# A change to a kernel

A Trainium2 kernel in Tile for eight cores. Each change is traced through the code before it is run; then its result is given, and at the end why.

## The inputs

From the reference program:

~~~python
D_MODEL = 1024
BATCH = 1
SEQ = 1024
DEPTH = 1
D_MIX = D_MODEL
HEAD_DIM = 64
ATTN_WIDTH = D_MIX // 2
CONV_WIDTH = D_MIX - ATTN_WIDTH
N_HEADS = ATTN_WIDTH // HEAD_DIM
N_KV_HEADS = 2
GQA_GROUP = N_HEADS // N_KV_HEADS
KV_WIDTH = N_KV_HEADS * HEAD_DIM
N_CONV_GROUPS = CONV_WIDTH // HEAD_DIM
WINDOW = 128
CONV_K = 3
IN_WIDTH = ATTN_WIDTH + 2 * KV_WIDTH + 3 * CONV_WIDTH
N_KEYS = 128
N_EXPERTS = N_KEYS * N_KEYS
PEER_HEADS = 8
PEER_TOPK = 16
D_KEY = 256
D_HALF = D_KEY // 2
PEER_CHUNK = 128
EPS = 1e-6
NEG = -1e30
kernel_name = "hybrid_swa_sink_shortconv_peer_adaln"
_drawn_inputs = setup_float32
def setup_float32(seed: int = 0) -> dict:
    key = jax.random.key(0)
    ks = jax.random.split(key, 20)
    D = D_MODEL
    f32 = jnp.float32
    return {
        "x": jax.random.normal(ks[0], (BATCH, SEQ, D), f32),
        "c": jax.random.normal(ks[1], (BATCH, D), f32),
        "w_ada": jax.random.normal(ks[2], (D, 6 * D), f32) * D ** -0.5,
        "b_ada": jax.random.normal(ks[3], (6 * D,), f32) * 0.02,
        "norm1_g": 1.0 + 0.02 * jax.random.normal(ks[4], (D,), f32),
        "w_in": jax.random.normal(ks[5], (D, IN_WIDTH), f32) * D ** -0.5,
        "b_in": jax.random.normal(ks[6], (IN_WIDTH,), f32) * 0.02,
        "attn_sinks": jax.random.normal(ks[7], (N_HEADS,), f32) * 0.5,
        "conv_w": jax.random.normal(ks[8], (CONV_K, CONV_WIDTH), f32) * CONV_K ** -0.5,
        "attn_out_g": 1.0 + 0.02 * jax.random.normal(ks[9], (ATTN_WIDTH,), f32),
        "conv_out_g": 1.0 + 0.02 * jax.random.normal(ks[10], (CONV_WIDTH,), f32),
        "w_out": jax.random.normal(ks[11], (D_MIX, D), f32) * D_MIX ** -0.5,
        "b_out": jax.random.normal(ks[12], (D,), f32) * 0.02,
        "norm2_g": 1.0 + 0.02 * jax.random.normal(ks[13], (D,), f32),
        "w_query": jax.random.normal(ks[14], (D, PEER_HEADS * D_KEY), f32) * D ** -0.5,
        "peer_keys1": jax.random.normal(ks[15], (PEER_HEADS, N_KEYS, D_HALF), f32) * D_HALF ** -0.5,
        "peer_keys2": jax.random.normal(ks[16], (PEER_HEADS, N_KEYS, D_HALF), f32) * D_HALF ** -0.5,
        "peer_u": jax.random.normal(ks[17], (N_EXPERTS, D), f32) * D ** -0.5,
        "peer_v": jax.random.normal(ks[18], (N_EXPERTS, D), f32) * PEER_HEADS ** -0.5,
        "final_g": 1.0 + 0.02 * jax.random.normal(ks[19], (D,), f32),
    }
def setup_float32(seed=0):
    import zlib
    import numpy as np
    out = dict(_drawn_inputs(seed))
    spreads = {}
    factors = {'norm1_g': 2.99,
     'b_in': 2.671,
     'attn_sinks': 173.701,
     'attn_out_g': 14.636,
     'conv_out_g': 14.258,
     'b_out': 10.459,
     'norm2_g': 10.682,
     'final_g': 21.519}
    for name, (base, spread) in spreads.items():
        noise = np.random.default_rng([zlib.crc32(name.encode()), seed]).standard_normal(out[name].shape)
        drawn = base * np.exp(spread * noise) if base else spread * noise
        out[name] = __import__('jax').numpy.asarray(drawn.astype(out[name].dtype))
    for name, factor in factors.items():
        out[name] = (out[name] * factor).astype(out[name].dtype)
    return out
def setup_inputs():
    return {k: jnp.asarray(v).astype(jnp.bfloat16) for k, v in setup_float32(0).items()}
~~~

## The kernel

This version passes the check below. Parts that the changes do not touch are left out, as marked.

~~~python
from concourse import mybir
import concourse.bass as bass
BF = mybir.dt.bfloat16
F16 = mybir.dt.float16
F32 = mybir.dt.float32
I32 = mybir.dt.int32
ALU = mybir.AluOpType
ACT = mybir.ActivationFunctionType
AX = mybir.AxisListType
C8 = ("core_a", "core_b", "hbm")
RG = [list(range(8))]
BIG = 1e30
EPS = 1e-6
def input_shard_spec():
    return {
        "w_ada": (None, C8),
        "b_ada": (C8,),
        "w_query": (None, C8),
        "peer_keys1": (C8, None, None),
        "peer_keys2": (C8, None, None),
        "peer_u": (C8, None),
        "peer_v": (C8, None),
    }
class DmaPacer:
    def __init__(self, tc, limit):
        self.tc, self.limit, self.past, self.acked = tc, limit, [], -1
# ... lines 27 to 40 left out
    def after(self, d, other):
        self.tc.add_manual_dep(
            d.ins,
            other.ins.name,
            mybir.DependencyInfo(mybir.DependencyClass.Sync, mybir.DependencyReason.DATA),
            reason="pace",
        )
def kernel(tc, ins, outs):
    nc = tc.nc
    out = outs[0]
    x = ins["x"]
    v, s, g, pe = nc.vector, nc.scalar, nc.gpsimd, nc.tensor
    with (
        tc.sbuf_pool(name="const", bufs=1) as cp,
        tc.sbuf_pool(name="big", bufs=1) as bp_,
        tc.psum_pool(name="ps", bufs=4) as pp,
        tc.tile_pool(name="dram", bufs=1, space=bass.MemoryType.DRAM) as dp,
        tc.manual_schedule(engines={mybir.EngineType.PE, mybir.EngineType.Activation, mybir.EngineType.DVE, mybir.EngineType.Pool, mybir.EngineType.SP}),
    ):
        def pbig(shape, dt=F32):
            return pp.tile(shape, dt, name="pbig", tag="pbig", bufs=4)
        K = 1024
        OFF = dict(
            win=0, xo=36 * K, xp=38 * K, xn=40 * K, hT=44 * K, dgw=161 * K, hall=0, wrecv=16 * K, ya=0,
            wada=48 * K, wout=60 * K, cg=113 * K, z=119 * K, ysq=121 * K, yg=123 * K, junk=76 * K, vt=48 * K,
            wq=149 * K, gt=81 * K, prin=149 * K, recv=95 * K, recv7=111 * K, iota16=89 * K, iota128=85 * K, a1=93 * K, a2=101 * K,
            ug=113 * K,
            unat=81 * K, keysn=153 * K, lsend=154 * K, lrecv=155 * K, wsend=149 * K,
            x1T=161 * K, h2T=165 * K, keyT=167 * K, fg=171 * K + 512, x1r=167 * K + 512,
            xT=109 * K, xb=173 * K, x1=173 * K, dg=177 * K, pr=177 * K, pT=181 * K, qT=185 * K, kT=186 * K, vv=164 * K, mixT=187 * K,
            osq=189 * K, on=191 * K, yc=192 * K, yr=125 * K, x1q=177 * K, xr=179 * K, x1g=183 * K, mg=187 * K,
            qr=36 * K, pk=38 * K, pk2=42 * K, oh0=181 * K, oh1=177 * K,
            t16_0=185 * K, t16_1=185 * K + 512, vl0=186 * K, vl1=186 * K + 512, ii0=187 * K, ii1=187 * K + 512,
            ib0=188 * K, ib1=188 * K + 256, cand=188 * K + 512, cand2=190 * K + 128, t16c=191 * K + 768,
            lists=192 * K + 256, pa0=193 * K, pa1=193 * K + 512, pb0=194 * K, pb1=194 * K + 256, gv=194 * K + 512, lT=161 * K, ltok=156 * K,
            y=181 * K, fjunk=185 * K, yo=187 * K,
        )
        class BP:
            def tile(self, shape, dt, name, bufs=1):
                return bp_.tile(shape, dt, name=name, tag=name, bufs=bufs, offset=OFF[name])
        bp = BP()
        def psm(shape, dt=F32):
            return pp.tile(shape, dt, name="psm", tag="psm", bufs=4)
        def pbig(shape, dt=F32):
            return pp.tile(shape, dt, name="pbig", tag="pbig", bufs=4)
        jmp = cp.tile([128, 128], F32, name="jmp")
        g.iota(jmp[:], pattern=[[1, 128]], base=0, channel_multiplier=-1, allow_small_or_imprecise_dtypes=True)
        epst = cp.tile([128, 1], F32, name="epst")
        g.memset(epst[:], EPS)
        ftab = cp.tile([128, 8], F32, name="ftab")
        g.memset(ftab[:], 0.0)
        g.memset(ftab[:, 0:1], 1.0)
        ada = cp.tile([128, 8, 6], F32, name="ada")
        ada_cc = tc.collective(replica_groups=RG, shared_outs=[ada[:]], sems=1)
        cc_ = ada_cc.__enter__()
        rows0 = cp.tile([14, 128], BF, name="rows0")
        s.dma_start(out=rows0[0:8, :], in_=ins["c"][0, :].rearrange("(k p) -> k p", p=128))
        s.dma_start(out=rows0[8:14, :], in_=ins["b_ada"][:].rearrange("(k p) -> k p", p=128))
        s.preload_act_table_set("natural_log_exp_and_others")
        pace = DmaPacer(tc, 1400 * 1024)
        wada = bp.tile([128, 8, 768], BF, name="wada")
        w_ada_v = ins["w_ada"].rearrange("(k p) n -> p k n", p=128)
        for q in range(4):
            pace(nc.sync, wada[:, 2 * q : 2 * q + 2, :], w_ada_v[:, 2 * q : 2 * q + 2, :])
        pid = nc.sync.partition_id()
        xo = bp.tile([128, 1024], BF, name="xo")
        xp = bp.tile([128, 1024], BF, name="xp")
        nc.sync.dma_start(out=xo[:], in_=x[0, bass.ds(pid * 128, 128), :])
        pace(nc.sync, xp[:], x[0, bass.ds(((pid + 7) % 8) * 128, 128), :])
        flag = cp.tile([128, 1], F32, name="flag")
        nc.sync.dma_start(out=flag[:], in_=ftab[:, bass.ds(pid, 1)])
        rows = cp.tile([62, 128], BF, name="rows")
        def vrow(r0, n, src):
            g.dma_start(out=rows[r0 : r0 + n, :], in_=src)
# ... lines 115 to 124 left out
        win = bp.tile([128, 8, 2304], BF, name="win")
        w_in_v = ins["w_in"].rearrange("(k p) n -> p k n", p=128)
        for q in range(2):
            pace(nc.sync, win[:, 2 * q : 2 * q + 2, 0:512], w_in_v[:, 2 * q : 2 * q + 2, 0:512])
        bv = cp.tile([128, 128], BF, name="bv")
        nc.sync.dma_start(out=bv[:], in_=b_in[640:768].partition_broadcast(128))
        sinks = cp.tile([128, 8], BF, name="sinks")
        nc.sync.dma_start(out=sinks[:], in_=ins["attn_sinks"][:].partition_broadcast(128))
        idb = cp.tile([128, 128], BF, name="idb")
        idh = cp.tile([128, 128], F16, name="idh")
        idf = cp.tile([128, 128], F32, name="idf")
        for t_ in (idb, idh, idf):
            v.tensor_scalar(out=t_[:], in0=jmp[:], scalar1=0.0, scalar2=None, op0=ALU.is_equal)
        onesb = cp.tile([128, 128], BF, name="onesb")
        v.memset(onesb[:], 1.0)
        halfs = cp.tile([128, 128], BF, name="halfs")
# ... lines 141 to 143 left out
        means = cp.tile([128, 128], BF, name="means")
        v.memset(means[:], 1.0 / 1024)
        mask = cp.tile([128, 256], BF, name="mask")
# ... lines 147 to 149 left out
        BANKS = (0, 3, 1, 2)
        def mask_mm(n):
            sp = pbig([128, 2, 256])
            pe.matmul(sp[:], lhsT=idb[:], rhs=mask[:].unsqueeze(1).to_broadcast([128, 2, 256]), start=True, stop=False)
            banks[n] = (4 * (n // 2) + n % 2, sp)
        def rsqrt(out, in_, r=slice(0, 128), bias=epst):
            s.activation(out=out, in_=in_, func=ACT.Ln, bias=bias[r, 0:1])
            s.activation(out=out, in_=out, func=ACT.Exp, scale=-0.5)
        def keep_warm(n, bank=pbig):
            warm = bank([128, 512])
            for _ in range(n):
                pe.matmul(warm[:], lhsT=idb[:], rhs=onesb[:].unsqueeze(1).to_broadcast([128, 4, 128]), start=True, stop=True)
# ... lines 162 to 164 left out
        vc0 = cp.tile([128, 8], F32, name="vc0")
        v.tensor_copy(out=vc0[:], in_=vp0[:, 0:8])
        badab = cp.tile([128, 6], BF, name="badab")
# ... lines 168 to 170 left out
        t1 = cp.tile([128, 8], F32, name="t1")
# ... lines 172 to 174 left out
        sil = cp.tile([128, 8], F16, name="sil")
        v.tensor_tensor(out=sil[:], in0=t1[:], in1=cc, op=ALU.mult)
        ss = cp.tile([128, 2], F32, name="ss")
        rs = cp.tile([128, 2], F32, name="rs")
        xns = []
        ssd = [cp.tile([128, 1], F32, name="ssd%d" % i) for i in range(2)]
        def norm_sq(i, xt):
            junk = bp.tile([128, 1024], BF, name="junk")
            s.activation(out=junk[:, 0:512], in_=xt[:, 0:512], func=ACT.Square, scale=1.0 / 32, accum_out=ss[:, i : i + 1])
            v.tensor_tensor_reduce(
                out=junk[:, 512:], in0=xt[:, 512:], in1=xt[:, 512:], scale=1.0 / 1024, scalar=EPS, op0=ALU.mult, op1=ALU.add, accum_out=ssd[i][:])
        def norm_ln(i):
            s.activation(out=rs[:, i : i + 1], in_=ss[:, i : i + 1], func=ACT.Ln, bias=ssd[i][:, 0:1])
        def norm_exp(i):
            s.activation(out=rs[:, i : i + 1], in_=rs[:, i : i + 1], func=ACT.Exp, scale=-0.5)
        def norm_x(i, xt):
            xn = bp.tile([128, 1024], F16, name="xn", bufs=2)
            v.tensor_scalar(out=xn[:], in0=xt[:], scalar1=rs[:, i : i + 1], scalar2=None, op0=ALU.mult)
            return xn
        hps = [pbig([128, 4, 256], F16) for _ in range(2)]
        def x_transpose(i, xn):
            for k in range(8):
                pe.transpose(hps[k // 4][:, k % 4, 128 * (1 - i) : 256 - 128 * i], xn[:, 128 * k : 128 * k + 128], idh[:])
        aps = psm([128, 6])
        def ada_mm(q):
            if q == 0:
                pe.matmul(aps[:], lhsT=idb[:], rhs=badab[:], start=True, stop=False)
            for k in (2 * q, 2 * q + 1):
                for j in range(6):
                    pe.matmul(aps[:, j : j + 1], lhsT=wada[:, k, 128 * j : 128 * j + 128], rhs=sil[:, k : k + 1], start=False, stop=(k == 7 and j == 5))
# ... lines 205 to 208 left out
        fold = cp.tile([128, 4, 64], BF, name="fold")
        v.memset(fold[:], 0.0)
        same = cp.tile([128, 128], F32, name="same")
        grp = cp.tile([128, 32], F32, name="grp")
        with nc.allow_low_precision(reason="one nonzero term"):
            for c in range(4):
                v.tensor_reduce(
                    out=fold[:, c, c::4], in_=idf[:].rearrange("p (r t) -> p t r", r=8), axis=AX.X, op=ALU.add)
        v.tensor_reduce(out=grp[:], in_=idf[:].rearrange("p (g c) -> p g c", c=4), axis=AX.X, op=ALU.add)
        v.tensor_scalar(
            out=same[:].rearrange("p (g c) -> p g c", c=4), in0=grp[:].unsqueeze(2).to_broadcast([128, 32, 4]),
            scalar1=1.0 / 1024, scalar2=None, op0=ALU.mult)
        amine = cp.tile([128, 6], F32, name="amine")
        v.tensor_copy(out=amine[:], in_=aps[:])
        inc = cc_.remote_dma_broadcast_einops(ada[:], amine[:], remote_sem=cc_.sems[0], repeat="R p k -> S p R k")
        iotab = cp.tile([128, 128], BF, name="iotab")
        sent = g.iota(iotab[:], pattern=[[1, 128]], base=0, channel_multiplier=0, allow_small_or_imprecise_dtypes=True)
        n_before = len(pace.past)
        for q in range(2, 4):
            pace(nc.sync, win[:, 2 * q : 2 * q + 2, 0:512], w_in_v[:, 2 * q : 2 * q + 2, 0:512])
        for q in range(2):
            pace(nc.sync, win[:, 4 * q : 4 * q + 4, 512:768], w_in_v[:, 4 * q : 4 * q + 4, 512:768])
        for h in range(2):
            for kh in range(2):
                ks = slice(4 * kh, 4 * kh + 4)
                for gi in range(3):
                    cs = slice(768 + 512 * gi + 256 * h, 1024 + 512 * gi + 256 * h)
                    pace(nc.sync, win[:, ks, cs], w_in_v[:, ks, cs])
        pace.after(pace.past[n_before][0], sent)
        keep_warm(4)
# ... lines 239 to 243 left out
        norm_exp(1)
        xTps = pbig([128, 8, 128], BF)
        for k in range(8):
            pe.transpose(xTps[:, k, :], xo[:, 128 * k : 128 * k + 128], idb[:])
        vc = cp.tile([128, 62], F32, name="vc")
        fnot = cp.tile([128, 1], F32, name="fnot")
        v.tensor_scalar(out=fnot[:], in0=flag[:], scalar1=-1.0, scalar2=1.0, op0=ALU.mult, op1=ALU.add)
        fbig = cp.tile([128, 1], F32, name="fbig")
# ... lines 252 to 261 left out
        xT = bp.tile([128, 8, 128], BF, name="xT")
        s.copy(out=xT[:], in_=xTps[:])
        dgw = bp.tile([128, 12, 128], F16, name="dgw")
        for i in (0, 4, 8, 1, 5, 9, 2, 6, 10, 3, 7, 11):
            g.tensor_scalar(out=dgw[:, i, :], in0=idh[:], scalar1=vc[:, 42 + i : 43 + i], scalar2=None, op0=ALU.mult)
        iotai = cp.tile([128, 4, 128], I32, name="iotai")
        g.iota(iotai[:], pattern=[[0, 4], [1, 128]], base=0, channel_multiplier=0)
        cpos = cp.tile([128, 8, 50], I32, name="cpos")
# ... lines 270 to 278 left out
        gs1 = cp.tile([128, 8], F32, name="gs1")
        v.scalar_tensor_tensor(out=gs1[:], in0=adf[:, 8:16], scalar=1.0, in1=vc[:, 0:8], op0=ALU.add, op1=ALU.mult)
        adh = cp.tile([128, 8], F16, name="adh")
        v.tensor_copy(out=adh[:], in_=adf[:, 40:48])
        g2 = cp.tile([128, 1024], F16, name="g2")
        for n in BANKS[:2]:
            mask_mm(n)
        vbd = cp.tile([128, 4], F32, name="vbd")
        v.tensor_tensor(out=vbd[:], in0=vc[:, 22:26], in1=vc[:, 26:30], op=ALU.subtract)
        hT = bp.tile([128, 8, 256], F16, name="hT")
        korder = (0, 4, 1, 5, 2, 3, 6, 7)
        for k in korder:
            src = hps[k // 4][:, k % 4, :]
            if k >= 4:
                s.activation(out=hT[:, k, :], in_=src, func=ACT.Identity, scale=gs1[:, k : k + 1], bias=adf[:, k : k + 1])
            else:
                v.tensor_scalar(out=hT[:, k, :], in0=src, scalar1=gs1[:, k : k + 1], scalar2=adf[:, k : k + 1], op0=ALU.mult, op1=ALU.add)
        nkb = cp.tile([128, 1], F32, name="nkb")
        v.tensor_scalar(out=nkb[:], in0=vc[:, 20:21], scalar1=-0.125, scalar2=None, op0=ALU.mult)
        nsink = cp.tile([128, 8], F32, name="nsink")
        v.tensor_scalar(out=nsink[:], in0=sinks[:], scalar1=-1.0, scalar2=None, op0=ALU.mult)
        gb = cp.tile([128, 8], F32, name="gb")
        v.tensor_tensor(out=gb[:], in0=adf[:, 16:24], in1=vc[:, 54:62], op=ALU.mult)
        xb = bp.tile([128, 8, 128], F32, name="xb")
        v.tensor_tensor(out=xb[:], in0=xT[:], in1=gb[:].unsqueeze(2).to_broadcast([128, 8, 128]), op=ALU.add)
        wout = bp.tile([128, 8, 1024], BF, name="wout")
        w_out_v = ins["w_out"].rearrange("(k p) n -> p k n", p=128)
        for q in (2, 0, 1, 3):
            pace(nc.sync, wout[:, 2 * q : 2 * q + 2, :], w_out_v[:, 2 * q : 2 * q + 2, :])
        u_v = ins["peer_u"].rearrange("(k p) n -> p k n", p=128)
        unat = []
        def load_u(n):
            for _ in range(n):
                q = len(unat)
                ut = bp.tile([128, 2, 1024], BF, name="unat", bufs=8)
                pace(nc.sync, ut[:], u_v[:, 2 * q : 2 * q + 2, :])
                unat.append(ut)
        load_u(5)
        qps = psm([128, 4, 128])
        qT = bp.tile([128, 4, 128], F16, name="qT")
        for n, k in enumerate(korder):
            for c in range(4):
                pe.matmul(
                    qps[:, c, :], lhsT=win[:, k, 128 * c : 128 * c + 128], rhs=hT[:, k, 128:256],
                    start=(n == 0 and c == 0), stop=(n == 7 and c == 3))
        v.tensor_tensor(out=qT[:], in0=qps[:], in1=vc[:, 16:20].unsqueeze(2).to_broadcast([128, 4, 128]), op=ALU.add)
        kps_ = psm([128, 256])
        for n, k in enumerate(korder):
            pe.matmul(kps_[:], lhsT=win[:, k, 512:640], rhs=hT[:, k, :], start=(n == 0), stop=(n == 7))
        kT = bp.tile([128, 2, 256], F16, name="kT")
        lo, hi = slice(0, 64), slice(64, 128)
        s.activation(out=kT[:, 0, :], in_=kps_[:], func=ACT.Identity, scale=-0.125, bias=nkb[:, 0:1])
        v.tensor_copy(out=kT[hi, 1, :], in_=kT[lo, 0, :])
        v.tensor_copy(out=kT[lo, 1, :], in_=kT[hi, 0, :])
        for n in BANKS[2:]:
            mask_mm(n)
        g2ps = [psm([128, 4, 128]) for _ in range(2)]
        for d in range(8):
            pe.matmul(g2ps[d // 4][:, d % 4, :], lhsT=adh[:, d : d + 1].to_broadcast([128, 128]), rhs=idh[:], start=True, stop=True)
        for hf in range(2):
            s.copy(out=g2[:, 512 * hf : 512 * hf + 512], in_=g2ps[hf][:].rearrange("p a b -> p (a b)"))
        for n in BANKS:
            hd = hi if n % 2 else lo
# ... lines 342 to 347 left out
        den = cp.tile([128, 8], F32, name="den")
        sk = cp.tile([128, 8], F32, name="sk")
        pr = bp.tile([128, 8, 256], BF, name="pr")
        pT = bp.tile([128, 8, 2, 128], BF, name="pT")
        negm = cp.tile([128, 8], F32, name="negm")
        def softmax(i):
            h0, sp = banks[i]
            hs = slice(h0, h0 + 3, 2)
            v.tensor_reduce(out=negm[:, hs], in_=sp[:], axis=AX.X, op=ALU.min)
            v.tensor_tensor(out=negm[:, hs], in0=negm[:, hs], in1=nsink[:, hs], op=ALU.min)
            for j in range(2):
                h = h0 + 2 * j
                s.activation(out=pr[:, h, :], in_=sp[:, j, :], func=ACT.Exp, scale=-1.0, bias=negm[:, h : h + 1], accum_out=den[:, h : h + 1])
        yc = bp.tile([128, 4, 128], F32, name="yc")
        yg = bp.tile([128, 4, 128], F32, name="yg")
        z = bp.tile([128, 4, 130], F16, name="z")
        def conv_mm(c, between=None):
            cu = psm([128, 512])
            for i in range(2):
                w0 = 1280 + 512 * i + 128 * c
                for k in range(8):
                    pe.matmul(cu[:, 130 * i : 130 * i + 130], lhsT=win[:, k, w0 : w0 + 128], rhs=hT[:, k, 126:256], start=(k == 0), stop=(k == 7))
                if between and i == 0:
                    between()
            for k in range(8):
                w0 = 768 + 128 * c
                pe.matmul(cu[:, 260:390], lhsT=win[:, k, w0 : w0 + 128], rhs=hT[:, k, 126:256], start=(k == 0), stop=(k == 7))
            return cu
        def conv_z(c, cu):
            cg = bp.tile([128, 2, 130], F32, name="cg", bufs=4)
            gates, bias = cu[:, 0:390].rearrange("p (s n) -> p s n", n=130)[:, 0::2, :], vc[:, 26 + c : 27 + c]
            if c < 1:
                v.tensor_scalar(out=cg[:], in0=gates, scalar1=bias, scalar2=None, op0=ALU.add)
            else:
                s.activation(out=cg[:], in_=gates, func=ACT.Identity, bias=bias)
            v.tensor_scalar(out=cg[:, 0, 0:2], in0=cg[:, 0, 0:2], scalar1=fnot[:, 0:1], scalar2=None, op0=ALU.mult)
            v.scalar_tensor_tensor(
                out=z[:, c, :], in0=cu[:, 130:260], scalar=vc[:, 30 + c : 31 + c], in1=cg[:, 0, :], op0=ALU.add, op1=ALU.mult)
            return cg
        def conv_taps(c, cu):
            for t in range(3):
                pe.matmul(cu[:, 0:128], lhsT=dgw[:, 4 * t + c, :], rhs=z[:, c, t : t + 128], start=(t == 0), stop=(t == 2))
        def conv_y(c, cu, bg):
            v.scalar_tensor_tensor(
                out=yc[:, c, :], in0=bg[:, 1, 2:130], scalar=vbd[:, c : c + 1], in1=cu[:, 0:128], op0=ALU.add, op1=ALU.mult)
            g.tensor_scalar(out=yg[:, c, :], in0=yc[:, c, :], scalar1=vc[:, 38 + c : 39 + c], scalar2=None, op0=ALU.mult)
        def p_transpose(i, eng=v.tensor_copy):
            h0 = banks[i][0]
            tp = pbig([128, 2, 2, 128], BF)
            for j in range(2):
                for jj in range(2):
                    pe.transpose(tp[:, j, jj, :], pr[:, h0 + 2 * j, 128 * jj : 128 * jj + 128], idb[:])
            eng(out=pT[:, h0 : h0 + 3 : 2], in_=tp[:])
        def u_turn(e):
            tp = (pbig if e in (3, 4) or e > 9 else psm)([128, 8, 128], BF)
            for k in range(8):
                pe.transpose(tp[:, k, :], unat[e // 2][:, e % 2, 128 * k : 128 * k + 128], idb[:])
            return tp
        def conv_sq(c0, n):
            ysq = bp.tile([128, 2, 128], BF, name="ysq", bufs=2)
            s.activation(out=ysq[:, 0:n], in_=yc[:, c0 : c0 + n, :], func=ACT.Square)
            return ysq
        def conv_mean(n, ysq):
            yss = psm([128, 256])
            pe.matmul(yss[:, 0 : 128 * n], lhsT=halfs[:], rhs=ysq[:, 0:n].rearrange("p a b -> p (a b)"), start=True, stop=True)
            return yss
        def conv_out_scale(c0, n, yss):
            rsqrt(yr[:, c0 : c0 + n, :].rearrange("p a b -> p (a b)"), yss[:, 0 : 128 * n])
        def conv_out_mul(c0, n):
            v.tensor_tensor(out=mixT[:, 4 + c0 : 4 + c0 + n, :], in0=yg[:, c0 : c0 + n, :], in1=yr[:, c0 : c0 + n, :], op=ALU.mult)
        def conv_out(c0, n, yss):
            conv_out_scale(c0, n, yss)
            conv_out_mul(c0, n)
        yr = bp.tile([128, 4, 128], F32, name="yr")
        mixT = bp.tile([128, 8, 128], F16, name="mixT")
# ... lines 423 to 425 left out
        vv = bp.tile([128, 2, 128], F16, name="vv")
# ... lines 427 to 434 left out
        bgs[1] = conv_z(1, cus[1])
        p_transpose(BANKS[2], s.copy)
        p_transpose(BANKS[3], s.copy)
        conv_taps(0, cus[0])
        conv_y(0, cus[0], bgs[0])
# ... lines 440 to 442 left out
        yss = conv_mean(2, ysq)
        ops_ = pbig([128, 8, 64])
        for h0 in (0, 5, 1, 4):
            for j in range(2):
# ... lines 447 to 451 left out
        den2 = cp.tile([128, 8], F32, name="den2")
        v.scalar_tensor_tensor(out=den2[:], in0=den[:], scalar=64.0 * EPS, in1=den[:], op0=ALU.mult, op1=ALU.mult)
        osq = bp.tile([128, 8, 64], F32, name="osq")
        s.activation(out=osq[:], in_=ops_[:], func=ACT.Square)
        oss = cp.tile([128, 8], F32, name="oss")
# ... lines 457 to 461 left out
        fac = cp.tile([128, 8], F32, name="fac")
        s.activation(out=fac[:], in_=oss[:], func=ACT.Ln, scale=1.0 / 64)
        s.activation(out=fac[:], in_=fac[:], func=ACT.Exp, scale=-0.5)
        on = bp.tile([128, 512], F16, name="on")
        def scale_o(hf):
            hs = slice(4 * hf, 4 * hf + 4)
            v.tensor_tensor(
                out=on[:].rearrange("p (h e) -> p h e", h=8)[:, hs], in0=ops_[:, hs],
                in1=fac[:, hs].unsqueeze(2).to_broadcast([128, 4, 64]), op=ALU.mult,
            )
# ... lines 472 to 474 left out
        ysq = conv_sq(2, 1)
        def o_turn(hf):
            onT = psm([128, 2, 128], F16)
            for c in range(2):
                pe.transpose(onT[:, c, :], on[:, 256 * hf + 128 * c : 256 * hf + 128 * c + 128], idh[:])
            return onT
        def o_gain(hf, onT):
            v.tensor_tensor(
                out=mixT[:, 2 * hf : 2 * hf + 2, :], in0=onT[:], in1=vc[:, 34 + 2 * hf : 36 + 2 * hf].unsqueeze(2).to_broadcast([128, 2, 128]), op=ALU.mult)
        mps = [pbig([128, 4, 128]) for _ in range(2)]
        def out_phase(ks, first=False, last=False, ds=range(8)):
            for d in ds:
                o_ = mps[d // 4][:, d % 4, :]
                cs = slice(128 * d, 128 * d + 128)
                for k in ks:
                    pe.matmul(o_, lhsT=wout[:, k, cs], rhs=mixT[:, k, :], start=(first and k == ks[0] and d % 4 == 0), stop=(last and k == ks[-1] and d % 4 == 3))
# ... lines 491 to 508 left out
        ug = bp.tile([128, 18, 1024], BF, name="ug")
        uT = [ug[:, e + 2, :].rearrange("p (k f) -> p k f", k=8) for e in range(16)]
        def u_transpose(e, eng=None):
            tp = u_turn(e)
            if eng is v:
                v.tensor_copy(out=uT[e], in_=tp[:])
            else:
                s.copy(out=uT[e], in_=tp[:])
        gs2 = cp.tile([128, 8], F32, name="gs2")
        v.scalar_tensor_tensor(out=gs2[:], in0=adf[:, 32:40], scalar=1.0, in1=vc[:, 8:16], op0=ALU.add, op1=ALU.mult)
        x1T = bp.tile([128, 8, 128], F32, name="x1T")
        x1q = bp.tile([128, 8, 128], BF, name="x1q")
        out_phase((2, 3))
        for ds in (range(4), range(4, 8)):
            out_phase((6, 7), last=True, ds=ds)
        for d in range(8):
            v.scalar_tensor_tensor(
                out=x1T[:, d, :], in0=mps[d // 4][:, d % 4, :], scalar=adf[:, 16 + d : 17 + d], in1=xb[:, d, :], op0=ALU.mult, op1=ALU.add)
        for ds in (slice(0, 4), slice(4, 6), slice(6, 8)):
            s.activation(out=x1q[:, ds, :], in_=x1T[:, ds, :], func=ACT.Square)
        u_t = [u_turn(e) for e in range(3)]
        keyT = bp.tile([128, 2, 128], BF, name="keyT")
        ssp = psm([128, 128])
        for d in range(8):
            pe.matmul(ssp[:], lhsT=means[:], rhs=x1q[:, d, :], start=(d == 0), stop=(d == 7))
        x1ps = [pbig([128, 4, 128]) for _ in range(2)]
        for d in range(8):
            pe.transpose(x1ps[d // 4][:, d % 4, :], x1T[:, d, :], idf[:])
        u_t += [u_turn(3), u_turn(4)]
        x1 = bp.tile([128, 8, 128], F32, name="x1")
        def x1_copy(hf):
            s.copy(out=x1[:, 4 * hf : 4 * hf + 4, :], in_=x1ps[hf][:])
        def u_copy(e, tp, eng):
            if eng is v:
                v.tensor_copy(out=uT[e], in_=tp[:])
            else:
                s.copy(out=uT[e], in_=tp[:])
        rsB = cp.tile([128, 128], F32, name="rsB")
        h2T = bp.tile([128, 4, 8, 32], F16, name="h2T")
        x1g = bp.tile([128, 8, 128], F32, name="x1g")
        for ds in (slice(0, 4), slice(4, 8)):
            v.tensor_tensor(out=x1g[:, ds, :], in0=x1T[:, ds, :], in1=gs2[:, ds].unsqueeze(2).to_broadcast([128, 4, 128]), op=ALU.mult)
        rsqrt(rsB[:], ssp[:])
        u_copy(0, u_t[0], v)
        x1_copy(0)
        xr = bp.tile([128, 8, 128], F32, name="xr")
        hall = bp.tile([128, 4, 8, 8, 32], F16, name="hall")
        hall_cc = tc.collective(replica_groups=RG, shared_outs=[hall[:, q] for q in range(4)], sems=4)
        cc_ = hall_cc.__enter__()
        hall_inc = []
        for q0, nq in ((0, 1), (1, 1), (2, 2)):
            ts = slice(32 * q0, 32 * (q0 + nq))
            v.tensor_tensor(
                out=xr[:, :, ts], in0=x1g[:, :, ts], in1=rsB[:, ts].unsqueeze(1).to_broadcast([128, 8, 32 * nq]), op=ALU.mult)
            v.tensor_tensor(
                out=h2T[:, q0 : q0 + nq].rearrange("p q k t -> p k q t"), in0=xr[:, :, ts].rearrange("p k (q t) -> p k q t", q=nq),
                in1=adf[:, 24:32].unsqueeze(2).unsqueeze(3).to_broadcast([128, 8, nq, 32]), op=ALU.add)
            for q in range(q0, q0 + nq):
                hall_inc.append(cc_.remote_dma_broadcast_einops(
                    hall[:, q], h2T[:, q], remote_sem=cc_.sems[q], repeat="R p k t -> S p R k t"))
        mark = cp.tile([128, 1], F32, name="mark")
        h2T_done = g.memset(mark[:], 0.0)
        u_copy(1, u_t[1], s)
        u_copy(2, u_t[2], s)
        x1_copy(1)
        for q in range(4):
            cc_.wait_inc(cc_.sems[q], hall_inc[q], acquire=[hall[:, q]])
        hall_cc.__exit__(None, None, None)
        n_before = len(pace.past)
        wq = bp.tile([128, 8, 256], BF, name="wq")
        pace(nc.sync, wq[:], ins["w_query"].rearrange("(k p) n -> p k n", p=128))
        keysn = bp.tile([128, 2, 128], BF, name="keysn")
        for i, nm in enumerate(("peer_keys1", "peer_keys2")):
            nc.sync.dma_start(out=keysn[:, i], in_=ins[nm][0])
        load_u(3)
        pace.after(pace.past[n_before][0], h2T_done)
        fg = bp.tile([128, 256], BF, name="fg")
        for c in range(4):
            nc.sync.dma_start(out=fg[c::4, :], in_=ins["final_g"][256 * c : 256 * c + 256].partition_broadcast(32))
        vt = bp.tile([128, 16, 1024], BF, name="vt")
        pv_v = ins["peer_v"].rearrange("(k p) n -> p k n", p=128)
        for q in range(8):
            pace(nc.sync, vt[:, 2 * q : 2 * q + 2, :], pv_v[:, 2 * q : 2 * q + 2, :])
        for e in range(3, 5):
            u_copy(e, u_t[e], s if e % 2 else v)
        x1d = dp.tile([128, 1024], F32, name="x1d")
        nc.sync.dma_start(out=x1d[:], in_=x1[:].rearrange("p a b -> p (a b)"))
        x1r = bp.tile([128, 4, 256], F32, name="x1r")
        for par in range(2):
            nc.sync.dma_start(
                out=x1r[64 * par : 64 * par + 64],
                in_=x1d[:].rearrange("(q s a) (c n) -> s (a c) q n", q=4, s=2, c=4)[par])
        t16 = [bp.tile([128, 8, 16], F32, name="t16_%d" % i) for i in range(2)]
        def q_group(hf, i):
            qp = psm([128, 4, 128])
            for k in range(8):
                pe.matmul(
                    qp[:].rearrange("p r (h t) -> p r h t", h=2), lhsT=wq[:, k, 128 * i : 128 * i + 128],
                    rhs=hall[:, :, 4 * hf : 4 * hf + 4, k, :].rearrange("p h r t -> p r h t"),
                    start=(k == 0), stop=(k == 7))
            qr = bp.tile([128, 4, 128], F16, name="qr", bufs=2)
            s.copy(out=qr[:], in_=qp[:])
            return qr
        def score_group(hf, i, qr):
            sp = psm([128, 4, 128])
            for hh in range(4):
                pe.matmul(sp[:, hh, :], lhsT=qr[:, hh, :], rhs=keyT[:, i, :], start=True, stop=True)
            pk = bp.tile([128, 4, 128], F32, name="pk", bufs=2)
            v.scalar_tensor_tensor(
                out=pk[:].bitcast(I32), in0=sp[:].bitcast(I32), scalar=-128, in1=iotai[:],
                op0=ALU.bitwise_and, op1=ALU.bitwise_or,
            )
            pk2 = bp.tile([128, 4, 128], F32, name="pk2", bufs=2)
            hd = range(4)
            tt = [t16[i][:, 4 * hf + hh, :] for hh in hd]
            for hh in hd:
                v.max(out=tt[hh][:, 0:8], in_=pk[:, hh, :])
            for hh in hd:
                v.match_replace(out=pk2[:, hh, :], in_to_replace=tt[hh][:, 0:8], in_values=pk[:, hh, :], imm_value=-3e38)
            for hh in hd:
                v.max(out=tt[hh][:, 8:16], in_=pk2[:, hh, :])
        gel = ug[:, 0:16, :]
        def a_part(e, q0, nq, bank):
            cs = slice(256 * (q0 % 2), 256 * (q0 % 2) + 256 * nq)
            for k in range(8):
                pe.matmul(bank[:, cs], lhsT=uT[e][:, k, :], rhs=hall[:, q0 : q0 + nq, :, k, :], start=(k == 0), stop=(k == 7))
        def a_gelu(e, hf, bank):
            s.activation(
                out=gel[:, e, :].rearrange("p (r q t) -> p q r t", r=8, q=4)[:, 2 * hf : 2 * hf + 2],
                in_=bank[:].rearrange("p (q r t) -> p q r t", q=2, r=8), func=ACT.Gelu)
        def a_block(e, halves=(0, 1)):
            for hf in halves:
                bank = pbig([128, 512])
                a_part(e, 2 * hf, 2, bank)
                a_gelu(e, hf, bank)
        for e in range(5, 8):
            u_transpose(e, v if e < 7 else s)
        early = [pbig([128, 512]) for _ in range(2)]
        for q in range(2):
            for e in range(2):
                a_part(e, q, 1, early[e])
        u_transpose(8, v)
        u_transpose(9, v)
        for e in range(2):
            a_gelu(e, 0, early[e])
        a_block(0, (1,))
        kps = psm([128, 2, 128], BF)
        for i in range(2):
            pe.transpose(kps[:, i, :], keysn[:, i, :], idb[:])
        v.tensor_copy(out=keyT[:], in_=kps[:])
        qr0 = q_group(0, 0)
        qr1 = q_group(0, 1)
        score_group(0, 0, qr0)
        score_group(0, 1, qr1)
        qr0 = q_group(1, 0)
        a_block(1, (1,))
        score_group(1, 0, qr0)
        qr1 = q_group(1, 1)
        u_transpose(10)
        u_transpose(11)
        score_group(1, 1, qr1)
        a_block(2)
        for e in range(12, 16):
            u_transpose(e)
        iota128 = bp.tile([128, 16, 128], BF, name="iota128")
        g.iota(iota128[:], pattern=[[1, 16], [0, 128]], base=0, channel_multiplier=0, allow_small_or_imprecise_dtypes=True)
        iota16 = bp.tile([128, 128, 16], BF, name="iota16")
        g.iota(iota16[:], pattern=[[1, 128], [0, 16]], base=0, channel_multiplier=0, allow_small_or_imprecise_dtypes=True)
        vals, idx = [], []
        for i in range(2):
            vl = bp.tile([128, 8, 16], F32, name="vl%d" % i)
            v.tensor_scalar(out=vl[:].bitcast(I32), in0=t16[i][:].bitcast(I32), scalar1=-128, scalar2=None, op0=ALU.bitwise_and)
            ii = bp.tile([128, 8, 16], I32, name="ii%d" % i)
            v.tensor_scalar(out=ii[:], in0=t16[i][:].bitcast(I32), scalar1=127, scalar2=None, op0=ALU.bitwise_and)
            ib = bp.tile([128, 16, 8], BF, name="ib%d" % i)
            v.tensor_copy(out=ib[:], in_=ii[:].rearrange("p h k -> p k h"))
            vals.append(vl)
            idx.append(ib)
        cand = bp.tile([128, 8, 50], F32, name="cand")
        o = 0
        for a in range(8):
            n = nb[a]
            v.tensor_tensor(
                out=cand[:, :, o : o + n], in0=vals[0][:, :, a : a + 1].to_broadcast([128, 8, n]),
                in1=vals[1][:, :, 0:n], op=ALU.add,
            )
# ... lines 695 to 700 left out
        cand2 = bp.tile([128, 8, 50], F32, name="cand2")
        t16c = bp.tile([128, 8, 16], F32, name="t16c")
# ... lines 703 to 708 left out
        lists = bp.tile([128, 3, 128], BF, name="lists")
        ti = t16c[:].rearrange("p h k -> p k h").bitcast(I32)
        for i in range(2):
            pa = bp.tile([128, 16, 8], I32, name="pa%d" % i)
# ... lines 713 to 716 left out
            pb = bp.tile([128, 128], BF, name="pb%d" % i)
            v.tensor_copy(out=pb[:], in_=pa[:].rearrange("p k h -> p (k h)"))
            oh = bp.tile([128, 16, 128], BF, name="oh%d" % i)
            v.tensor_tensor(out=oh[:], in0=pb[:].unsqueeze(1).to_broadcast([128, 16, 128]), in1=iota128[:], op=ALU.is_equal)
            ohv = oh[:].rearrange("p a (k h) -> p a k h", k=16)
            v.tensor_tensor(out=ohv, in0=ohv, in1=idx[i][:].unsqueeze(2).to_broadcast([128, 16, 16, 8]), op=ALU.mult)
            for n in (8, 4, 2):
                v.tensor_tensor(out=oh[:, 0:n, :], in0=oh[:, 0:n, :], in1=oh[:, n : 2 * n, :], op=ALU.add)
            v.tensor_tensor(out=lists[:, i, :], in0=oh[:, 0, :], in1=oh[:, 1, :], op=ALU.add)
        FIRST = 8
        for e in range(3, 6):
            a_block(e)
        gv = bp.tile([128, 8, 16], F32, name="gv")
        v.tensor_scalar(out=gv[:].bitcast(I32), in0=t16c[:].bitcast(I32), scalar1=-256, scalar2=None, op0=ALU.bitwise_and)
        gm = cp.tile([128, 8, 1], F32, name="gm")
        v.tensor_copy(out=gm[:], in_=gv[:, :, 0:1])
        v.tensor_tensor(out=gv[:], in0=gv[:], in1=gm[:].to_broadcast([128, 8, 16]), op=ALU.subtract)
        s.activation(out=gv[:], in_=gv[:], func=ACT.Exp)
        gsum = cp.tile([128, 8], F32, name="gsum")
        v.tensor_reduce(out=gsum[:], in_=gv[:], axis=AX.X, op=ALU.add)
        v.reciprocal(out=gsum[:], in_=gsum[:])
        v.tensor_tensor(
            out=lists[:, 2, :].rearrange("p (k h) -> p h k", h=8), in0=gv[:],
            in1=gsum[:].unsqueeze(2).to_broadcast([128, 8, 16]), op=ALU.mult,
        )
        lsend = bp.tile([128, 8, 3, 16], BF, name="lsend")
        v.tensor_copy(out=lsend[:], in_=lists[:].rearrange("p i (k r) -> p r i k", k=16))
        lrecv = bp.tile([128, 8, 3, 16], BF, name="lrecv")
        with tc.collective(replica_groups=RG, shared_outs=[lrecv[:]], sems=1) as cc_:
            inc = cc_.remote_dma_broadcast_einops(
                lrecv[:].rearrange("p r i k -> p r (i k)"), lsend[:].rearrange("p r i k -> p r (i k)"),
                remote_sem=cc_.sems[0], rearrange="R p S a -> S p R a")
            cc_.wait_inc(cc_.sems[0], inc, acquire=[lrecv[:]])
        a_block(6)
        wrecv = bp.tile([128, 8, 8, 16, 16], BF, name="wrecv")
        def one_hots(p):
            a1 = bp.tile([128, 128, 16], BF, name="a1", bufs=2)
            a2 = bp.tile([128, 128, 16], BF, name="a2", bufs=2)
            sel = [lT[:, i, 16 * p : 16 * p + 16].unsqueeze(1).to_broadcast([128, 128, 16]) for i in range(3)]
            v.tensor_tensor(out=a1[:], in0=sel[0], in1=iota16[:], op=ALU.is_equal)
            v.tensor_tensor(out=a2[:], in0=sel[1], in1=iota16[:], op=ALU.is_equal)
            v.tensor_tensor(out=a1[:], in0=sel[2], in1=a1[:], op=ALU.mult)
            return a1, a2
        ohs = []
        wincs = []
        with tc.collective(replica_groups=RG, shared_outs=[wrecv[:, p] for p in range(8)], sems=8) as cc_:
            def w_piece(p):
                a1, a2 = ohs[p]
                ws = bp.tile([128, 128, 16], BF, name="wsend", bufs=3)
                for t4 in range(4):
                    wp = psm([128, 4, 128])
                    for t in range(4):
                        tt = 4 * t4 + t
                        pe.matmul(wp[:, t, :], lhsT=a2[:, :, tt], rhs=a1[:, :, tt], start=True, stop=True)
                    s.copy(out=ws[:, :, 4 * t4 : 4 * t4 + 4], in_=wp[:].rearrange("p t i -> p i t"))
                wincs.append(cc_.remote_dma_broadcast_einops(
                    wrecv[:, p], ws[:], remote_sem=cc_.sems[p], rearrange="R p (S a) t -> S p R a t"))
            a_block(7)
            ltok = bp.tile([128, 3, 128], BF, name="ltok")
            v.tensor_copy(out=ltok[:].rearrange("p i (h k) -> p h i k", h=8), in_=lrecv[:])
            lps = psm([128, 3, 128], BF)
            for i in range(3):
                pe.transpose(lps[:, i, :], ltok[:, i, :], idb[:])
            lT = bp.tile([128, 3, 128], BF, name="lT")
            v.tensor_copy(out=lT[:], in_=lps[:])
            ohs.append(one_hots(0))
            for e in range(FIRST, 16):
                a_block(e)
                p = e - FIRST
                if p < 7:
                    ohs.append(one_hots(p + 1))
                w_piece(p)
            for p in range(8):
                cc_.wait_inc(cc_.sems[p], wincs[p], acquire=[wrecv[:, p]])
        recv = bp.tile([128, 4, 8, 256], BF, name="recv")
        recv7 = bp.tile([128, 1024], BF, name="recv7")
        y = bp.tile([128, 256], F32, name="y")
        fjunk = bp.tile([128, 256], BF, name="fjunk")
        yo = bp.tile([128, 256], BF, name="yo")
        fs = cp.tile([128, 1], F32, name="fs")
        fr = cp.tile([128, 1], F32, name="fr")
        ya = bp.tile([128, 4, 8, 256], BF, name="ya")
        s.preload_act_table_set("natural_log_exp_and_others")
        out_v = out[0].rearrange("(r q p) (c n) -> q (p c) r n", q=4, p=32, c=4)
        def gate_mul(p, parts=((0, 16),)):
            gt = bp.tile([128, 16, 8, 16], BF, name="gt", bufs=3)
            for a, b in parts:
                v.tensor_tensor(
                    out=gt[:, a:b], in0=gel.rearrange("p e (r t) -> p e r t", r=8)[:, a:b, :, 16 * p : 16 * p + 16],
                    in1=wrecv[:, p].rearrange("p r a t -> p a r t")[:, a:b], op=ALU.mult,
                )
            return gt
        rincs = {}
        with tc.collective(
            replica_groups=RG, shared_outs=[recv[:], recv7[:], ya[:]], sems=15,
        ) as cc_:
            def pieces(p):
                return ((0, 512), (512, 768), (768, 1024)) if p == 7 else ((0, 512), (512, 1024))
            def mm2(p, gt, between):
                pr_ = bp.tile([128, 1024], BF, name="prin", bufs=3)
                between(-1)
                for i, (a, b) in enumerate(pieces(p)):
                    op_ = pbig([128, 512])
                    for e in range(16):
                        pe.matmul(
# ... lines 822 to 834 left out
            def half(p):
                return slice(64 * (p % 2), 64 * (p % 2) + 64)
            def add_up(q, ps):
                for p in ps:
                    cc_.wait_inc(cc_.sems[p], rincs[p], acquire=[recv[half(p), q]])
                r = slice(half(ps[0]).start, half(ps[-1]).stop)
                v.tensor_reduce(out=y[r], in_=recv[r, q].rearrange("p r n -> p n r"), axis=AX.X, op=ALU.add)
                v.tensor_tensor(out=y[r], in0=y[r], in1=x1r[r, q, :], op=ALU.add)
                s.activation(out=fjunk[r], in_=y[r], func=ACT.Square, accum_out=fs[r])
            def add_up_last():
                r = slice(64, 128)
                sums = psm([128, 256])
                for key in (7, 8, 9):
                    a, b, inc = rincs[key]
                    cc_.wait_inc(cc_.sems[key], inc, acquire=[recv7[:, a:b]])
                    for c in range(a // 256, b // 256):
                        pe.matmul(sums[r, :], lhsT=fold[:, c, :], rhs=recv7[:, 256 * c : 256 * c + 256], start=(c == 0), stop=(c == 3))
                v.tensor_tensor(out=y[r], in0=sums[r, :], in1=x1r[r, 3, :], op=ALU.add)
                s.activation(out=fjunk[r], in_=y[r], func=ACT.Square, accum_out=fs[r])
            def final(q, key, r=slice(0, 128)):
                tot = psm([128, 1])
                pe.matmul(tot[r], lhsT=same[r, r], rhs=fs[r], start=True, stop=True)
                rsqrt(fr[r], tot[r], r)
                v.scalar_tensor_tensor(out=yo[r], in0=y[r], scalar=fr[r, 0:1], in1=fg[r], op0=ALU.mult, op1=ALU.mult)
                inc = cc_.remote_dma_broadcast_einops(ya[r, q], yo[r], remote_sem=cc_.sems[key], repeat="R p n -> S p R n")
                cc_.wait_inc(cc_.sems[key], inc, acquire=[ya[r, q]])
                nc.sync.dma_start(out=out_v[q, r], in_=ya[r, q])
            def behind(p, i):
                if i == -1 and p == 7:
                    add_up(3, (6,))
                elif i == 0 and p and p % 2 == 0:
                    add_up(p // 2 - 1, (p - 2, p - 1))
                elif i == 1 and p and p % 2 == 0:
                    final(p // 2 - 1, 9 + p // 2)
# ... lines 869 to 877 left out
~~~

## The check

Each version is built for the chip and then run in the instruction-level simulator with its race detector on. The run must end, and the outputs must be finite and agree with the reference within bounds. A version can fail by a data race, a semaphore race, a deadlock, NaN or inf, wrong values, a read of memory that it has not written, or a refusal by the build. The simulator fills memory that was never written with NaN and refuses most reads of bytes that still belong to an earlier tile. Tile gives a tile its slot at its first write; tiles of one tag take their slots in the order in which the code first writes them, while other ready work may be reordered; a deadlock over slots is found when the kernel is built.

## Change 1, to the kernel above

~~~diff
--- before.py
+++ after.py
@@ -65,16 +65,17 @@
             wada=48 * K, wout=60 * K, cg=113 * K, z=119 * K, ysq=121 * K, yg=123 * K, junk=76 * K, vt=48 * K,
             wq=149 * K, gt=81 * K, prin=149 * K, recv=95 * K, recv7=111 * K, iota16=89 * K, iota128=85 * K, a1=93 * K, a2=101 * K,
             ug=113 * K,
-            unat=81 * K, keysn=153 * K, lsend=154 * K, lrecv=155 * K, wsend=149 * K,
+            keysn=153 * K, lsend=154 * K, lrecv=155 * K, wsend=149 * K,
             x1T=161 * K, h2T=165 * K, keyT=167 * K, fg=171 * K + 512, x1r=167 * K + 512,
             xT=109 * K, xb=173 * K, x1=173 * K, dg=177 * K, pr=177 * K, pT=181 * K, qT=185 * K, kT=186 * K, vv=164 * K, mixT=187 * K,
             osq=189 * K, on=191 * K, yc=192 * K, yr=125 * K, x1q=177 * K, xr=179 * K, x1g=183 * K, mg=187 * K,
             qr=36 * K, pk=38 * K, pk2=42 * K, oh0=181 * K, oh1=177 * K,
             t16_0=185 * K, t16_1=185 * K + 512, vl0=186 * K, vl1=186 * K + 512, ii0=187 * K, ii1=187 * K + 512,
             ib0=188 * K, ib1=188 * K + 256, cand=188 * K + 512, cand2=190 * K + 128, t16c=191 * K + 768,
-            lists=192 * K + 256, pa0=193 * K, pa1=193 * K + 512, pb0=194 * K, pb1=194 * K + 256, gv=194 * K + 512, lT=161 * K, ltok=156 * K,
+            lists=192 * K + 256, pa0=193 * K, pa1=193 * K + 512, pb0=194 * K, pb1=194 * K + 256, gv=194 * K + 512, lT=165 * K, ust=177 * K, ltok=156 * K,
             y=181 * K, fjunk=185 * K, yo=187 * K,
         )
+        OFF.update({"unat%d" % q: (81 + 4 * q) * K for q in range(8)})
         class BP:
             def tile(self, shape, dt, name, bufs=1):
                 return bp_.tile(shape, dt, name=name, tag=name, bufs=bufs, offset=OFF[name])
@@ -310,7 +311,7 @@
         def load_u(n):
             for _ in range(n):
                 q = len(unat)
-                ut = bp.tile([128, 2, 1024], BF, name="unat", bufs=8)
+                ut = bp.tile([128, 2, 1024], BF, name="unat%d" % q)
                 pace(nc.sync, ut[:], u_v[:, 2 * q : 2 * q + 2, :])
                 unat.append(ut)
         load_u(5)
@@ -531,13 +532,7 @@
         ssp = psm([128, 128])
         for d in range(8):
             pe.matmul(ssp[:], lhsT=means[:], rhs=x1q[:, d, :], start=(d == 0), stop=(d == 7))
-        x1ps = [pbig([128, 4, 128]) for _ in range(2)]
-        for d in range(8):
-            pe.transpose(x1ps[d // 4][:, d % 4, :], x1T[:, d, :], idf[:])
         u_t += [u_turn(3), u_turn(4)]
-        x1 = bp.tile([128, 8, 128], F32, name="x1")
-        def x1_copy(hf):
-            s.copy(out=x1[:, 4 * hf : 4 * hf + 4, :], in_=x1ps[hf][:])
         def u_copy(e, tp, eng):
             if eng is v:
                 v.tensor_copy(out=uT[e], in_=tp[:])
@@ -550,7 +545,6 @@
             v.tensor_tensor(out=x1g[:, ds, :], in0=x1T[:, ds, :], in1=gs2[:, ds].unsqueeze(2).to_broadcast([128, 4, 128]), op=ALU.mult)
         rsqrt(rsB[:], ssp[:])
         u_copy(0, u_t[0], v)
-        x1_copy(0)
         xr = bp.tile([128, 8, 128], F32, name="xr")
         hall = bp.tile([128, 4, 8, 8, 32], F16, name="hall")
         hall_cc = tc.collective(replica_groups=RG, shared_outs=[hall[:, q] for q in range(4)], sems=4)
@@ -570,7 +564,6 @@
         h2T_done = g.memset(mark[:], 0.0)
         u_copy(1, u_t[1], s)
         u_copy(2, u_t[2], s)
-        x1_copy(1)
         for q in range(4):
             cc_.wait_inc(cc_.sems[q], hall_inc[q], acquire=[hall[:, q]])
         hall_cc.__exit__(None, None, None)
@@ -591,13 +584,6 @@
             pace(nc.sync, vt[:, 2 * q : 2 * q + 2, :], pv_v[:, 2 * q : 2 * q + 2, :])
         for e in range(3, 5):
             u_copy(e, u_t[e], s if e % 2 else v)
-        x1d = dp.tile([128, 1024], F32, name="x1d")
-        nc.sync.dma_start(out=x1d[:], in_=x1[:].rearrange("p a b -> p (a b)"))
-        x1r = bp.tile([128, 4, 256], F32, name="x1r")
-        for par in range(2):
-            nc.sync.dma_start(
-                out=x1r[64 * par : 64 * par + 64],
-                in_=x1d[:].rearrange("(q s a) (c n) -> s (a c) q n", q=4, s=2, c=4)[par])
         t16 = [bp.tile([128, 8, 16], F32, name="t16_%d" % i) for i in range(2)]
         def q_group(hf, i):
             qp = psm([128, 4, 128])
@@ -668,8 +654,6 @@
         u_transpose(11)
         score_group(1, 1, qr1)
         a_block(2)
-        for e in range(12, 16):
-            u_transpose(e)
         iota128 = bp.tile([128, 16, 128], BF, name="iota128")
         g.iota(iota128[:], pattern=[[1, 16], [0, 128]], base=0, channel_multiplier=0, allow_small_or_imprecise_dtypes=True)
         iota16 = bp.tile([128, 128, 16], BF, name="iota16")
@@ -741,6 +725,14 @@
         )
         lsend = bp.tile([128, 8, 3, 16], BF, name="lsend")
         v.tensor_copy(out=lsend[:], in_=lists[:].rearrange("p i (k r) -> p r i k", k=16))
+        for e in range(12, 16):
+            ut = bp.tile([128, 1024], BF, name="ust", bufs=4)
+            v.transpose(out=ut[:], in_=unat[e // 2][:, e % 2, :])
+            for i in range(4):
+                for j in range(4):
+                    nc.sync.dma_start(
+                        out=uT[e][32 * j : 32 * j + 32, :, 32 * i : 32 * i + 32],
+                        in_=ut[32 * i : 32 * i + 32, :].rearrange("p (k m a) -> p m k a", k=8, m=4)[:, j])
         lrecv = bp.tile([128, 8, 3, 16], BF, name="lrecv")
         with tc.collective(replica_groups=RG, shared_outs=[lrecv[:]], sems=1) as cc_:
             inc = cc_.remote_dma_broadcast_einops(
@@ -785,6 +777,20 @@
                 p = e - FIRST
                 if p < 7:
                     ohs.append(one_hots(p + 1))
+                if p == 2:
+                    x1 = bp.tile([128, 1024], F32, name="x1")
+                    v.transpose(out=x1[:], in_=x1T[:].rearrange("p k t -> p (k t)"))
+                    x1d = dp.tile([128, 1024], F32, name="x1d")
+                    for i in range(4):
+                        for j in range(4):
+                            nc.sync.dma_start(
+                                out=x1d[32 * j : 32 * j + 32, :].rearrange("t (k i a) -> t i k a", k=8, i=4)[:, i],
+                                in_=x1[32 * i : 32 * i + 32, :].rearrange("p (k m a) -> p m k a", k=8, m=4)[:, j])
+                    x1r = bp.tile([128, 4, 256], F32, name="x1r")
+                    for par in range(2):
+                        nc.sync.dma_start(
+                            out=x1r[64 * par : 64 * par + 64],
+                            in_=x1d[:].rearrange("(q s a) (c n) -> s (a c) q n", q=4, s=2, c=4)[par])
                 w_piece(p)
             for p in range(8):
                 cc_.wait_inc(cc_.sems[p], wincs[p], acquire=[wrecv[:, p]])
~~~

### Trace

1. Hunks in order.
 a. OFF: `unat` goes; `unat0`..`unat7` at 81+4q K; `lT` moves from 161K to 165K; `ust` arrives at 177K.
 b. `load_u`: one tag per tile, bufs=1.
 c. `x1ps` (two pbig tiles), 8 PE transposes, old `x1` and both `x1_copy` calls go.
 d. The early `x1d` and `x1r` DMAs go.
 e. `u_transpose(12..15)` goes (pbig, ACT copies).
 f. After `lsend`: four `ust` tiles, `v.transpose`, 64 SP DMAs into `uT[12..15]`.
 g. At p == 2: `x1` as [128,1024] F32, `v.transpose`, 16 DMAs into `x1d`, two into `x1r`.

2. Hunks a and b, addresses of `unat`. Each tile is 2·1024·2 = 4096 B, so q=0 holds 81–85K, q=4 97–101K, q=7 109–113K. The end, 113K, is where `ug` starts. `unat.append(ut)` keeps list indexing: e=12 and 13 use `unat[6]` (105–109K), e=14 and 15 use `unat[7]` (109–113K). Each tag has one tile, so no slot is reused.

3. Do tiles now written earlier than the late reads land on `unat6` or `unat7`? `iota128` is 16·128·2 = 4K at 85–89K (`unat1`, e=2,3) and `iota16` is 89–93K (`unat2`, e=4,5); `u_turn(2..5)` read those earlier. `a1` takes 93–101K and `a2` 101–109K. The second `a2` slot lies on `unat6`, but its first write is `one_hots(1)`, DVE code after the four `v.transpose` calls. `recv` (95–111K) and `recv7` (111–113K) are shared outputs entered after the wrecv collective. `gt` is 81–93K. Each of these overlaps comes later in the code, and Tile's release of the `unat` tile carries the order.

4. `lT` at 165K. It is 3·128·2 = 768 B, 165K–165.75K. `h2T` held 4·8·32·2 = 2K there, read by the hall broadcasts. Can `lT` be written while a send still reads `h2T`? The write is `v.tensor_copy(out=lT[:], in_=lps[:])`; it follows `cc_.wait_inc(cc_.sems[q], hall_inc[q], ...)` and a whole further lists exchange. The releases depend on all accessors, the broadcast source among them. The same kind of reuse occurs with `wsend` bufs=3 over eight pieces, so a send's source must be released by its send there too. `vv` ends at 164.5K and `keyT` starts at 167K.

5. Why the move matters: `x1T` is 8·128·4 = 4K, 161–165K, and is now read at p == 2. Writers into 161–165K after `x1T`: old `lT`, gone from there; `wsend` is 149K plus 3·4K, ending exactly at 161K; `dgw` (161–164K) and `vv` are earlier. `prin` ends at 155K. `x1T` stays intact until its late read.

6. Hunk c, removed waits. The PE transposes of `x1T`, the two ACT copies and their pbig releases go. Does the pbig order still progress? `mps` takes two tiles, read by the `x1T` DVE operations; `u_turn(3)` and `u_turn(4)` then take two more, released by `u_copy(3)` and `u_copy(4)` before `early` needs its tiles. psm holds `u_t[0..2]` and `ssp`, four in all, as written. There is less demand than before and no new circular dependence. `x1_copy` has no remaining printed call.

7. Hunks d and e: `x1r` is read first in `add_up`, after the wrecv block, so its new write precedes it. `uT[12..15]` are read first in `a_block(12)`, in the FIRST loop; hunk f is written before that loop. The `u_transpose` calls for 10 and 11 remain, and `u_transpose(5..9)` too.

8. Hunk f, the data. The Trainium skill's VectorE page says the DVE transposes 32×32 blocks independently, which is the trap: no full 128×128 transpose results. Test whether the DMAs finish the job. `unat[32i+c, 128k+32m+a]` is expert 32i+c, channel 128k+32m+a. After the block transpose, `ut[32i+a, 128k+32m+c]` holds that element.
 The DMA source for (i,j) is `ut[32i+p, 128k+32j+a']`, so expert 32i+a', channel 128k+32j+p. The destination is `uT[e][32j+p, k, 32i+a']`, which must hold expert 32i+a', channel 128k+32j+p. They agree. Trips: (0,0) moves the diagonal block; (1,2) moves partitions 32–63, columns 128k+64.., into partitions 64–95, columns 32..63; (3,3) the last diagonal. Sixteen trips cover 4×4 blocks for all eight k.

9. Shapes: the source after `[:, j]` is [32,8,32], the destination [32,8,32]. Both are BF, so there is no cast on SP's hardware queue. Partitions come from dim 0 on both sides. Descriptors are 32·8 = 256 per side over 16 engines, far below 65,535. The 64 B runs are slow, but the skill states that as a rate matter.

10. `ust`: 2K each, four slots, 177–185K, four tiles, so no slot waits. `oh1` (177–181K) and `oh0` (181–185K) are last read by the DVE add into `lists`, before `lsend`; `ust` is written on DVE after that. `xr`, `x1g` and `x1q` ended long before. `t16_0` starts at 185K. Later `y` (181–182K) overlaps `ust` slot 2, whose readers are SP DMAs; the DMA accesses are in the tile's release, and `a_block(14)` waits on those same DMAs.

11. `ug` aliasing: `uT[e]` is slot e+2, so 14–17; `gel` writes slot e. `a_gelu(14)` overwrites `uT[12]` after `a_block(12)` on PE, and `a_gelu(15)` overwrites `uT[13]`. At hunk f only gel slots up to 5 have been written, so the DMAs destroy no gel data. PE's read of `uT[12]` must wait for 16 DMAs; `ug` is one tile with access tracking, so these are ordinary RAW edges.

12. Do 64 unpaced SP DMAs share a semaphore unsafely? The skill warns that two DMAs in flight on one semaphore can satisfy an earlier count. Tile assigns all these semaphores and there are eight hardware-DMA processors; the kernel sets none by hand here. The printed code cannot show how a processor is reused while busy. A residual risk remains, but no faulty line.

13. SP order: `vt` loads, then 64 uT DMAs (needing DVE transposes), then 18 x1 DMAs, then output stores. DVE's transposes need `unat6` and `unat7` loaded by earlier SP entries (`load_u(3)`). `v.transpose` of `x1T` needs nothing from PE at that point. PE at `a_block(12)`, p=4, needs SP DMAs whose DVE source precedes `one_hots(0)`. No cycle follows. `DmaPacer.__call__` is left out; the new DMAs do not call it.

14. Hunk g data: `x1T[32i+c, k, 32m+a]` is token 32m+a, channel 128k+32i+c. `x1[32i+a, 128k+32m+c]` gets it. The DMA reads `x1[32i+p, 128k+32j+a']`, token 32j+p, channel 128k+32i+a', and writes `x1d[32j+p, 128k+32i+a']`. Correct; for example (1,2) puts tokens 64–95 at channels 128k+32... `x1d` is thus token-major, as the unchanged `x1r` view expects. FP32 is moved, not computed.

15. Space and order in g: `x1` is 4K at 173–177K, over dead `xb`; `x1r` is 4K, 167.5–171.5K, up to `fg`. The two `x1r` DMAs read `x1d` written by 16 DMAs; queue order alone would not suffice, but `x1d` is a Tile DRAM tile, so semaphore waits are made.

16. Operand rules: `v.transpose` has one SBUF input and an SBUF output, dtypes equal, 128 and 1024 both multiples of 32. The Trainium skill does not say whether a 4-byte element is refused; its 32×32 description names no dtype limit.

17. Weighing: all index maps close, address reuse closes, and no queue cycle is visible. The riskiest access is the late `v.transpose` of `x1T`, closed by `lT=165 * K`; next are the 64 scattered DMAs, closed by `in_=ut[32 * i : 32 * i + 32, :]...[:, j]` against `uT[e][32 * j : ...]`. The remaining doubts are builder acceptance of the F32 transpose and DMA semaphore reuse. The forecast is that the version should pass.

Verdict before the run: it passes the check (chance of passing: 77 in 100).

### Result

The version passed the check.

## Why change 1 passed

A near version deadlocked:

~~~text
concourse.bass_interp.DeadlockException: Deadlock detected!
Tile iota128_1221 (needed by I-1222, InstIota from kernel.py::657) is waiting for a slot of tag 'iota128' (without tag= or offset=, a tile's tag is its name) of pool 'big' (bufs=1); live tiles on the bytes of that tag's free slots: unat_925.
If tiles on the same bytes must be live at the same time, give one of them other bytes, for example with offset= or a larger ring window.
Core 0, ins I-1224, InstIota from kernel.py::659 deadlocked waiting for instruction I-1222, InstIota from kernel.py::657 to start in instruction I-1224
[cut]
~~~

From that version to this one:

~~~diff
--- before.py
+++ after.py
@@ -66,5 +66,5 @@
             wq=149 * K, gt=81 * K, prin=149 * K, recv=95 * K, recv7=111 * K, iota16=89 * K, iota128=85 * K, a1=93 * K, a2=101 * K,
             ug=113 * K,
-            unat=81 * K, keysn=153 * K, lsend=154 * K, lrecv=155 * K, wsend=149 * K,
+            keysn=153 * K, lsend=154 * K, lrecv=155 * K, wsend=149 * K,
             x1T=161 * K, h2T=165 * K, keyT=167 * K, fg=171 * K + 512, x1r=167 * K + 512,
             xT=109 * K, xb=173 * K, x1=173 * K, dg=177 * K, pr=177 * K, pT=181 * K, qT=185 * K, kT=186 * K, vv=164 * K, mixT=187 * K,
@@ -76,4 +76,5 @@
             y=181 * K, fjunk=185 * K, yo=187 * K,
         )
+        OFF.update({"unat%d" % q: (81 + 4 * q) * K for q in range(8)})
         class BP:
             def tile(self, shape, dt, name, bufs=1):
@@ -311,5 +312,5 @@
             for _ in range(n):
                 q = len(unat)
-                ut = bp.tile([128, 2, 1024], BF, name="unat", bufs=8)
+                ut = bp.tile([128, 2, 1024], BF, name="unat%d" % q)
                 pace(nc.sync, ut[:], u_v[:, 2 * q : 2 * q + 2, :])
                 unat.append(ut)
~~~

The likeliest break was a slot cycle. `iota128` occupies 85–89K; tiles 6 and 7 now stay live until `v.transpose(out=ut[:], in_=unat[e // 2][:, e % 2, :])`. That DVE code comes after the `oh` compares that read `iota128[:]`.

In the near version one tag had eight slots, and tiles took slots at first write. `load_u(3)` is written after the turns of e=0..4, so slots 0 and 1 could be free by then. The message puts a live `unat` tile, `unat_925`, on 85–89K. It must be tile 6 or 7: every other tile's reads are PE transposes written before `iota128` and not needing it, so those tiles are released without it.

`iota128` then waited for that tile, whose release waited for DVE work behind the compares, which waited for `iota128`. I-1224 queued behind I-1222.

`OFF.update({"unat%d" % q: (81 + 4 * q) * K ...})` with `name="unat%d" % q` pins tiles 6 and 7 to 105–113K. Only `unat1`, read by turns 2 and 3, shares 85–89K. The original shared tag was safe because `u_transpose(12..15)` stood before `iota128`.

The rule, a tile gets its slot at first write and waits for live tiles on those bytes, comes from the stated Tile behaviour and the message.

On a chip. No chip run of this version is shown, and a pass in the simulator leaves that open.

The trace in hindsight. Steps 2 and 3 decided it: "Each tag has one tile, so no slot is reused", and `iota128` falls on `unat1`, not `unat6` or `unat7`. They did not see that a shared ring would let late tiles take early slots, and step 17 ranked the `x1T` read riskier. 

Step 4's support is weak: `wait_inc` itself executes nothing here. Its `h2T` order rests on Tile's release and on `wsend` behaving alike, which is a guess. Step 12 also left DMA semaphore reuse to Tile.

The pass settles builder acceptance of the F32 transpose (step 16) and, in the simulator only, the semaphore doubt.

To carry over. When a change keeps tiles of a multi-slot tag live longer, check which slots the late-written ones can take, and whether a tile overlaid on those bytes must be written before their last readers can run.
